# A change to a kernel

A Trainium2 kernel in Tile. Each change is traced through the code before it is run; then its result is given, and at the end why.

## The inputs

From the reference program:

~~~python
D_MODEL = 1024
BATCH = 1
SEQ = 256
DEPTH = 4
N_MIXERS = 4
N_S5_LAYERS = (DEPTH + 3) // 4
N_MLSTM_LAYERS = (DEPTH + 2) // 4
N_FOX_LAYERS = (DEPTH + 1) // 4
N_RWKV_LAYERS = DEPTH // 4
NORM_EPS = 1e-6
D_FF = 4 * D_MODEL
S5_GROUP_CH = 16
S5_GROUPS = D_MODEL // S5_GROUP_CH
S5_STATE = 64
S5_DT_MIN = 1e-3
S5_DT_MAX = 1e-1
M_HEADS = 8
M_V_DIM = D_MODEL // M_HEADS
M_QK_DIM = M_V_DIM // 2
M_CONV = 4
M_CHUNK = 64
M_NORM_EPS = 1e-6
ML_IN = 2 * M_HEADS * M_QK_DIM + 2 * M_HEADS * M_V_DIM + 2 * M_HEADS
F_HEAD_DIM = 64
F_HEADS = D_MODEL // F_HEAD_DIM
F_QBLOCK = 128
F_IN = 4 * F_HEADS * F_HEAD_DIM + F_HEADS
R_HEAD_DIM = 64
R_HEADS = D_MODEL // R_HEAD_DIM
R_DECAY_LORA = int(max(32, round(1.8 * D_MODEL ** 0.5 / 32) * 32))
R_AAA_LORA = int(max(32, round(1.8 * D_MODEL ** 0.5 / 32) * 32))
R_GATE_LORA = int(max(32, round(0.6 * D_MODEL ** 0.8 / 32) * 32))
R_LN_EPS = 64e-5
R_IN = 3 * D_MODEL + R_DECAY_LORA + R_AAA_LORA + R_GATE_LORA
~~~

The reference program's inputs, by name, type and shape:

~~~text
x: float32 [1, 256, 1024]
mlp_norm_g: float32 [4, 1024]
mlp_w_up: float32 [4, 1024, 4096]
mlp_w_down: float32 [4, 4096, 1024]
final_norm_g: float32 [1024]
s5_norm_g: float32 [1, 1024]
s5_a_re: float32 [1, 64, 64]
s5_a_im: float32 [1, 64, 64]
s5_log_dt: float32 [1, 64]
s5_b_re: float32 [1, 64, 64, 16]
s5_b_im: float32 [1, 64, 64, 16]
s5_c_re: float32 [1, 64, 16, 64]
s5_c_im: float32 [1, 64, 16, 64]
s5_d: float32 [1, 1024]
s5_w_glu: float32 [1, 1024, 2048]
s5_b_glu: float32 [1, 2048]
ml_norm_g: float32 [1, 1024]
ml_w_in: float32 [1, 1024, 3088]
ml_conv_w: float32 [1, 4, 1024]
ml_conv_b: float32 [1, 1024]
ml_b_i: float32 [1, 8]
ml_b_f: float32 [1, 8]
ml_head_g: float32 [1, 1024]
ml_w_out: float32 [1, 1024, 1024]
fox_norm_g: float32 [1, 1024]
fox_w_in: float32 [1, 1024, 4112]
fox_b_f: float32 [1, 16]
fox_w_out: float32 [1, 1024, 1024]
rw_norm_g: float32 [1, 1024]
rw_mu: float32 [1, 6, 1024]
rw_w_in: float32 [1, 1024, 3360]
rw_w0: float32 [1, 1024]
rw_w_up: float32 [1, 64, 1024]
rw_a0: float32 [1, 1024]
rw_a_up: float32 [1, 64, 1024]
rw_g_up: float32 [1, 160, 1024]
rw_k_k: float32 [1, 1024]
rw_k_a: float32 [1, 1024]
rw_r_k: float32 [1, 16, 64]
rw_ln_g: float32 [1, 1024]
rw_ln_b: float32 [1, 1024]
rw_w_out: float32 [1, 1024, 1024]
~~~

## The kernel

This version passes the check below. Parts that the changes do not touch are left out, as marked.

~~~python
from contextlib import ExitStack
import numpy as np
import concourse.bass as bass
import concourse.tile as tile
from concourse import mybir
F32 = mybir.dt.float32
F32R = mybir.dt.float32r
U8 = mybir.dt.uint8
AF = mybir.ActivationFunctionType
ALU = mybir.AluOpType
AX = mybir.AxisListType
PSUM = bass.MemoryType.PSUM
# ... lines 13 to 19 left out
        self.at = None
class Clock:
# ... lines 22 to 34 left out
    def box(a):
# ... lines 36 to 39 left out
        off, ps = a.bass_ap.offset, ap[0][0]
# ... lines 41 to 53 left out
        for w, xs in ((False, ins), (True, outs)):
# ... lines 55 to 137 left out
        ev.at = max(self.clock.mark, self.cur)
# ... lines 139 to 192 left out
class Trunk:
    def __init__(self, ctx, tc, i, o):
# ... lines 195 to 218 left out
        self.ident = self.const.tile([128, 128], F32, name="ident")
# ... lines 220 to 225 left out
    def ps(self, name="ps", tag=None):
        self.nps += 1
        return self.pp.tile([128, 512], F32, name=name, tag=tag or self.tags[self.nps % len(self.tags)])
# ... lines 229 to 246 left out
    def turn(self, out, in_, rows):
        ident = self.ident[rows, rows]
        if out.start_partition() == 0:
            self.nc.tensor.transpose(out, in_, ident)
        else:
            self.nc.tensor.matmul(out, in_, ident, start=True, stop=True)
# ... lines 253 to 258 left out
    def meansq(self):
# ... lines 260 to 265 left out
        ss = self.sm.tile([128, 2], F32, name="ss", tag="ss")
# ... lines 267 to 278 left out
    def turned(self, n, accs=False):
        ps = []
# ... lines 281 to 317 left out
        nc.scalar.copy(out=rb, in_=p[:, :T])
# ... lines 319 to 334 left out
    def lead(self, groups, xhl, out):
        nc = self.nc
        ps = [self.ps("pa") for _ in groups]
# ... lines 338 to 379 left out
    def resid(self, acc, tt, n, scale=None):
# ... lines 381 to 387 left out
    def tail(self, acc, last, scale=None, pool=None):
# ... lines 389 to 399 left out
        def add(tt, n):
# ... lines 401 to 453 left out
    def final(self):
# ... lines 455 to 458 left out
        for tt in range(2):
            for n in range(2):
                s = slice(n * 512, (n + 1) * 512)
# ... lines 462 to 468 left out
def s5(K):
    nc, i = K.nc, K.i
    od = Order(K, "s5")
    R = (slice(0, 64), slice(64, 128))
    with ExitStack() as st:
        P = lambda **k: st.enter_context(K.tc.tile_pool(**k))
        one = P(name="s51", bufs=1)
        dbl = P(name="s52", bufs=2)
        tt_, ts_, stt = nc.vector.tensor_tensor, nc.vector.tensor_scalar, nc.vector.scalar_tensor_tensor
        M, A, S = ALU.mult, ALU.add, ALU.subtract
# ... lines 479 to 487 left out
        braw = K.ev.tile([36, 512], F32, name="braw", tag="lo")
        nc.gpsimd.memset(braw, 0.0)
        for o in (0, 32):
            nc.sync.dma_start(out=braw[o:o + 4], in_=i["s5_b_glu"])
        bsel = K.ev.tile([36, 4, 128], F32, name="bsel", tag="lo")
# ... lines 493 to 498 stand in the diff
            return v[n]
        ar, ai = par[:, 0], par[:, 1]
        dt = new("dt")
        nc.scalar.activation(out=dt, in_=par[:, 2], func=AF.Exp)
        tt_(out=new("lr"), in0=dt, in1=ar, op=M)
        tt_(out=new("th"), in0=dt, in1=ai, op=M)
        nc.scalar.activation(out=new("mag"), in_=v["lr"], func=AF.Exp)
        nc.scalar.activation(out=new("mag4"), in_=v["lr"], func=AF.Exp, scale=4.0)
        big = 12582912.0
        ts_(out=new("k"), in0=v["th"], scalar1=float(0.5 / np.pi), scalar2=big, op0=M, op1=A)
        ts_(out=v["k"], in0=v["k"], scalar1=-big, scalar2=None, op0=A)
        r = v["th"]
        for c in (6.28125, 0.0019350051879882812, 3.019916050561733e-07):
            stt(out=r, in0=v["k"], scalar=-c, in1=r, op0=M, op1=A)
        ts_(out=r, in0=r, scalar1=3.1415925, scalar2=-3.1415925, op0=ALU.min, op1=ALU.max)
        nc.scalar.activation(out=new("ra"), in_=r, func=AF.Abs)
        ts_(out=v["ra"], in0=v["ra"], scalar1=-1.0, scalar2=float(np.pi / 2), op0=M, op1=A)
# ... lines 516 to 519 left out
        tt_(out=pw[:, 0, :, 0], in0=v["mag"], in1=v["cs"], op=M)
        tt_(out=pw[:, 1, :, 0], in0=v["mag"], in1=v["sn"], op=M)
        def tt_(out, in0, in1, op):
            for n in range(2 if len(out.shape) == 5 else 0):
                nc.vector.tensor_tensor(out=out[:, n], in0=in0[:, n], in1=in1[:, n], op=op)
            if len(out.shape) < 5:
                nc.vector.tensor_tensor(out=out, in0=in0, in1=in1, op=op)
        def cmul(o, a, b, t):
            tt_(out=o, in0=a[0], in1=b, op=M)
            tt_(out=t, in0=a[1], in1=b, op=M)
            tt_(out=o[:, 0], in0=o[:, 0], in1=t[:, 1], op=S)
            tt_(out=o[:, 1], in0=o[:, 1], in1=t[:, 0], op=A)
        ri = lambda f: (f(0), f(1))
        p1 = ri(lambda n: pw[:, n, :, 0])
        w2 = lambda a, n: a.unsqueeze(1).broadcast_to([128, 2, 32, n])
        cmul(pw[:, :, :, 1:2], ri(lambda n: w2(pw[:, n, :, 0:1], 1)), pw[:, :, :, 0:1], tmp[:, :, :, 0:1])
        cmul(pw[:, :, :, 2:], ri(lambda n: w2(pw[:, n, :, 1:2].broadcast_to([128, 32, 2]), 2)), pw[:, :, :, :2], tmp)
        tt_(out=new("inv"), in0=ar, in1=ar, op=M)
        tt_(out=new("i2"), in0=ai, in1=ai, op=M)
        tt_(out=v["inv"], in0=v["inv"], in1=v["i2"], op=A)
# ... lines 540 to 544 left out
        tt_(out=cr, in0=v["zr"], in1=ar, op=M)
        tt_(out=new("c2"), in0=p1[1], in1=ai, op=M)
        tt_(out=cr, in0=cr, in1=v["c2"], op=A)
        tt_(out=cr, in0=cr, in1=v["inv"], op=M)
        tt_(out=ci, in0=p1[1], in1=ar, op=M)
        tt_(out=v["c2"], in0=v["zr"], in1=ai, op=M)
        tt_(out=ci, in0=ci, in1=v["c2"], op=S)
        tt_(out=ci, in0=ci, in1=v["inv"], op=M)
        cmul(cp[:, :, :, 1:], ri(lambda n: w2(pw[:, n, :, :3], 3)), cp[:, :, :, 0:1].broadcast_to([128, 2, 32, 3]), ct)
        nc.gpsimd.tensor_tensor(out=dg[:, 0], in0=dg[:, 0], in1=dg[:, 1], op=M)
        rb = K.rstd_row(K.rstd())
        rm = K.ev.tile([128, 64, 4], F32, name="rm", tag="hi")
        rs = one.tile([128, 64], F32, name="rs")
# ... lines 558 to 568 left out
        bk = 1.5 * 2.0 ** 9
        ts_(out=ang, in0=r, scalar1=float(2 / np.pi), scalar2=None, op0=M)
        ts_(out=hi, in0=ang, scalar1=bk, scalar2=None, op0=A)
        ts_(out=hi, in0=hi, scalar1=-bk, scalar2=None, op0=A)
        for n, c in enumerate((6.28125, 0.0019350051879882812, 3.019916050561733e-07)):
            stt(out=lo, in0=hi, scalar=-c / 4, in1=lo if n else r, op0=M, op1=A)
        ts_(out=lo, in0=lo, scalar1=float(2 / np.pi), scalar2=None, op0=M)
# ... lines 576 to 579 left out
        Vv, win, wi, qq, ss_ = {}, {}, {}, {}, {}
        g3 = lambda a: a.unsqueeze(1).unsqueeze(4).broadcast_to(s4)
        b3 = lambda a: a.unsqueeze(3).broadcast_to(s4)
        evs = lambda: [Event() for _ in range(4)]
        kt_ev, in_ev, turn_ev, out_ev, scan_ev, y_ev, g_ev = [evs() for _ in range(7)]
        def turning(q):
            if q > 1:
                yield scan_ev[q - 2]
            gs = slice(8 * q, 8 * q + 8)
            f, turns = rot[:, 1, gs], rot[:, 0, gs]
            lon = dbl.tile([128, 8, 64], F32, name="lon", tag="lon", bufs=1)
            for g in range(8):
                at = lambda a: a[:, 8 * q + g:8 * q + g + 1]
                nc.scalar.activation(out=turns[:, g], in_=iota, func=AF.Copy, scale=at(hi))
                nc.scalar.activation(out=f[:, g], in_=iota, func=AF.Identity, scale=at(ang), bias=bigc)
                nc.scalar.activation(out=lon[:, g], in_=iota, func=AF.Copy, scale=at(lo))
            yield
            stt(out=f, in0=f, scalar=-big, in1=turns, op0=A, op1=S)
            tt_(out=f, in0=f, in1=lon, op=S)
# ... lines 599 to 602 left out
            nc.scalar.activation(out=c, in_=c, func=AF.Sin, scale=float(-2 * np.pi), bias=qpi)
            nc.scalar.activation(out=f, in_=f, func=AF.Sin, scale=float(-2 * np.pi))
            od.fire(turn_ev[q])
        def inmap(q):
            if q > 1:
                yield kt_ev[q - 2]
            gs = slice(8 * q, 8 * q + 8)
            e = dbl.tile(s4, F32, name="E", tag="E")
            cbd = cbds[q % 2]
            for g2 in range(2):
                nc.scalar.copy(out=cbd[R[g2], 0, :, g2], in_=bc[R[g2], 2, gs])
                nc.scalar.mul(cbd[R[g2], 1, :, g2], bc[R[g2], 3, gs], -1.0)
            skip = dbl.tile([64, 8, 2, 16], F32, name="skip", tag="skip")
            nc.gpsimd.tensor_tensor(out=skip, in0=dg[:, 0, gs].unsqueeze(3).broadcast_to([64, 8, 2, 16]),
                                    in1=hmask[:64].unsqueeze(1).unsqueeze(1).broadcast_to([64, 8, 2, 16]), op=M)
            t = dbl.tile(s4, F32, name="t4", tag="t4", bufs=1)
            bg = dbl.tile([128, 2, 8, 16], F32, name="bg", tag="bg", bufs=1)
            tt_(out=bg, in0=bc[:, :2, gs], in1=bc[:, 4, gs].unsqueeze(1).broadcast_to([128, 2, 8, 16]), op=M)
# ... lines 621 to 646 stand in the diff
            for g in range(8):
                for n in range(2):
                    nc.tensor.matmul(pk[:, g].rearrange("p a h -> p (a h)"), flat(e[:, n, g]),
                                     cbd[:, n, g].rearrange("p a h -> p (a h)"), start=(g + n == 0), stop=False)
            nc.tensor.matmul(pk.rearrange("p g a h -> p (g a h)"), K.ident[:64, :64], skip.rearrange("p g a h -> p (g a h)"),
                             start=False, stop=True)
            kt = dbl.tile([128, 8, 16], F32, name="kt", tag="kt")
            for g2 in range(2):
                nc.scalar.copy(out=kt[R[g2]], in_=pk[:, :, g2])
            od.fire(kt_ev[q])
            yield
            if q > 1:
                yield y_ev[q - 2]
            p = K.ps("wi").rearrange("p (j g h) -> p j g h", j=4, g=8)
            for j in range(4):
                nc.tensor.matmul(p[:, j].rearrange("p g h -> p (g h)"), sel[:, j], kt.rearrange("p g h -> p (g h)"),
                                 start=True, stop=True)
            wi[q] = dbl.tile([128, 8, 4, 16], F32, name="wi", tag="wi")
            nc.scalar.copy(out=wi[q], in_=p.rearrange("p j g h -> p g j h"))
        def outmap(q):
            if q > 1:
                yield y_ev[q - 2]
            gs = slice(8 * q, 8 * q + 8)
            o = Vv[q] = Vb[:, q % 2]
            t = dbl.tile(s4, F32, name="t4", tag="t4", bufs=1)
            tt_(out=o, in0=g3(pw[:, 0, gs]), in1=b3(bc[:, 2:4, gs]), op=M)
            tt_(out=t, in0=g3(pw[:, 1, gs]), in1=b3(bc[:, 2:4, gs]), op=M)
            tt_(out=o[:, 0], in0=o[:, 0], in1=t[:, 1], op=S)
            stt(out=o[:, 1], in0=o[:, 1], scalar=-1.0, in1=t[:, 0], op0=M, op1=S)
        def scan(q):
            yield in_ev[q]
            yield turn_ev[q]
            if q > 1:
# ... lines 680 to 686 stand in the diff
            t = dbl.tile([128, 2, 8, 64], F32, name="t", tag="t", bufs=1)
            c2, s2 = [a.unsqueeze(1).broadcast_to([128, 2, 8, 64]) for a in (c, s)]
            tt_(out=w, in0=qq[q], in1=c2, op=M)
            tt_(out=t, in0=qq[q], in1=s2, op=M)
            tt_(out=w[:, 0], in0=w[:, 0], in1=t[:, 1], op=A)
            tt_(out=w[:, 1], in0=w[:, 1], in1=t[:, 0], op=S)
            yield
            f = lambda a: a.rearrange("p g n -> p (g n)")
            for n in range(2):
                nc.vector.tensor_tensor_scan(out=f(t[:, n]), data0=f(dec), data1=f(w[:, n]), initial=0.0, op0=M, op1=A)
            ss = ss_[q] = dbl.tile([128, 2, 8, 65], F32, name="ss", tag="ss")
            nc.gpsimd.memset(ss[:, :, :, 0:1], 0.0)
            yield
            cmul(ss[:, :, :, 1:], (c2, s2), t, w)
            od.fire(scan_ev[q])
        def outputs(q):
            yield scan_ev[q]
            yield outs[q]
            yield ins[q]
            ss = ss_[q]
            p = K.ps("y").rearrange("p (g n) -> p g n", g=8)
            for g in range(8):
                for n in range(3):
                    for g2 in range(2):
                        a, b = (Vv[q][R[g2], n, g], ss[R[g2], n, g, :64]) if n < 2 else (wi[q][R[g2], g], x4[R[g2], 8 * q + g])
                        nc.tensor.matmul(p[R[g2], g], a.rearrange("p j h -> p (j h)"), b, start=(n == 0), stop=(n == 2))
            od.fire(y_ev[q])
            yield
            y = K.ev.tile([128, 8, 64], F32, name="y", tag="r")
            nc.scalar.activation(out=y, in_=p, func=AF.Gelu_apprx_tanh)
            bounce = K.dram.tile([128, 512], F32, name=f"s5_y{q}")
            nc.scalar.dma_start(out=bounce, in_=y.rearrange("p g n -> p (g n)"))
            ym = K.ev.tile([128, 2, 4, 64], F32, name="ym", tag="hi")
            nc.scalar.dma_start(out=ym.rearrange("p a j n -> p (a j) n"),
                                in_=bounce.rearrange("(a h) (g n) -> (h g) a n", h=16, n=64))
            yield
            for n in range(2):
                k = 2 * q + n
                nat = ym[:, n].rearrange("p j n -> p n j")
                nc.scalar.copy(out=gx[:, k].rearrange("p (n j) -> p n j", j=4), in_=nat)
                nc.scalar.copy(out=ghl[:, k, 0], in_=gx[:, k])
            yield
            for n in range(2):
                k = 2 * q + n
                tt_(out=ghl[:, k, 1], in0=gx[:, k], in1=ghl[:, k, 0].bitcast(F32), op=S)
            od.fire(g_ev[q])
        def bias(acc, r):
# ... lines 734 to 736 left out
        def gated(acc, r, tt):
            fs = slice(r * 512, (r + 1) * 512)
            z = K.ev.tile([128, 512], F32, name="z2", tag="s")
            z1 = K.ev.tile([128, 512], F32, name="z1", tag="r")
            nc.scalar.activation(out=z, in_=acc[2 * tt + 1], func=AF.Tanh, scale=0.5)
            stt(out=z1, in0=z, scalar=1.0, in1=acc[2 * tt], op0=A, op1=M)
            stt(out=K.h[tt][:, fs], in0=z1, scalar=0.5, in1=K.h[tt][:, fs], op0=M, op1=A)
        acc0, acc1 = K.accs(), []
        def glu0():
            yield bias_ev
            bias(acc0, 0)
# ... lines 748 to 761 left out
        def glu1():
            for ev in y_ev:
                yield ev
            acc1.extend([K.pp.tile([128, 512], F32, name=f"g{n}", tag=("ps", "pa")[n % 2]) for n in range(4)])
            bias(acc1, 1)
# ... lines 767 to 769 left out
        def pre():
            nc.scalar.copy(out=two_, in_=bsel)
            nc.scalar.copy(out=bhl, in_=braw)
            tt_(out=bhl[32:36], in0=braw[32:36], in1=bhl[32:36].bitcast(F32), op=S)
        tt_(out=rm, in0=rb.rearrange("p (n s) -> p n s", s=4), in1=smask.unsqueeze(1).broadcast_to([128, 64, 4]), op=M)
# ... lines 775 to 815 left out
def fox(K):
    nc, i = K.nc, K.i
    od = Order(K, "fox")
    with ExitStack() as st:
        P = lambda **k: st.enter_context(K.tc.tile_pool(**k))
        one = P(name="fx1", bufs=1)
        dbl = P(name="fx2", bufs=2)
# ... lines 823 to 828 left out
        bias = [one.tile([128, 16, 128], F32, name="bias0"), one.tile([128, 16, T], F32, name="bias1")]
# ... lines 830 to 835 left out
        def gates(pf):
# ... lines 837 to 865 left out
        def v_evac(k, p):
            nc.scalar.activation(out=v[:, k // 2, (k % 2) * 512:(k % 2 + 1) * 512], in_=p, func=AF.Identity,
                                 scale=rh[:, k // 2:k // 2 + 1])
        def attend(qk, pair, j):
# ... lines 870 to 880 left out
            for e_ in range(2):
# ... lines 882 to 885 left out
                rs = dbl.tile([128, 2], F32, name="rs", tag="rs", bufs=4)
                for tt in range(2):
                    o, n = 128 * tt, 128 * (tt + 1)
                    nc.vector.tensor_tensor_reduce(out=p[:, o:o + n], in0=sc[e_][:, o:o + n], in1=bias[tt][:, hd, :n],
                                                   scale=1.0, scalar=-3.0e38, op0=ALU.add, op1=ALU.max,
# ... lines 891 to 976 left out
        K.tail(acc, last, pool=P(name="fx3", bufs=2))
def mlstm(K):
    nc, i = K.nc, K.i
    od = Order(K, "mlstm")
    V = VEC
    with ExitStack() as st:
        P = lambda **k: st.enter_context(K.tc.tile_pool(**k))
        one = P(name="ml1", bufs=1)
        dbl = P(name="ml2", bufs=2)
# ... lines 986 to 1005 left out
        def gates(pf):
# ... lines 1007 to 1042 left out
        def conv(b, p):
# ... lines 1044 to 1048 left out
            for j in range(2):
                ft = 2 * b + j
                w = lambda n: K.vecs[:, cw + n * KT + ft:cw + n * KT + ft + 1]
                nc.scalar.activation(out=a[:, j], in_=zp[:, j, :T], func=AF.Identity, scale=w(0),
                                     bias=K.vecs[:, cb + ft:cb + ft + 1])
# ... lines 1054 to 1084 left out
        def outp(b):
# ... lines 1086 to 1090 left out
            yn = dbl.tile([128, 2, 2, 128], F32, name="yn", tag="yn")
# ... lines 1092 to 1113 left out
            py = K.ps("py")
# ... lines 1115 to 1165 left out
        K.tail(acc, last, pool=P(name="ml3", bufs=2))
def rwkv(K):
    nc, i = K.nc, K.i
    od = Order(K, "rwkv")
    V = VEC
    SHAPE4 = [128, 4, 4, 64]
    R = (slice(0, 64), slice(64, 128))
    with ExitStack() as st:
        P = lambda **k: st.enter_context(K.tc.tile_pool(**k))
        one = P(name="rw1", bufs=1)
        dbl = P(name="rw2", bufs=2)
        col = lambda n, c: K.vecs[:, V[n] + c:V[n] + c + 1]
# ... lines 1178 to 1214 left out
        bk, bkT = [None] * 4, [None] * 4
        prod, bv = [None] * 4, [None] * 4
        sv = one.tile([128, 2, 2, 4, 4, 64], F32, name="sv")
# ... lines 1218 to 1224 left out
        yn, rbm, Yt = [None] * 2, [None] * 2, [None] * 2
# ... lines 1226 to 1228 left out
        bank = lambda n, k: K.pacc.tile([128, 512], F32, name=n, tag=f"acc{k}")
        u3 = lambda t: t.rearrange("p a c t -> p (a c) t")
        def k_part(b, xk):
            hf, ps0 = b // 2, slice(2 * (b % 2), 2 * (b % 2) + 2)
            bk[b] = one.tile([128, 2, 4, 2, 64], F32, name="bk", tag="bk", bufs=5)
            t4 = lambda n, **k: K.ev.tile([128, 2, 4, 64], F32, name=n, **k)
            flat = lambda t: t.rearrange("p a c t -> p (a c t)")
# ... lines 1236 to 1242 left out
            for j in range(2):
                js = slice(j * T, (j + 1) * T)
# ... lines 1245 to 1248 left out
            for j in range(2):
                js = slice(j * T, (j + 1) * T)
# ... lines 1251 to 1262 left out
            pk = out[0]
            pk4 = pk.rearrange("p (a c t) -> p a c t", a=2, c=4)
            kr = t4("kr", tag="lo")
            for j in range(2):
                nc.scalar.activation(out=flat(kr)[:, j * T:(j + 1) * T], in_=pk[:, j * T:(j + 1) * T], func=AF.Identity,
                                     scale=col("rw_k_k", 2 * b + j))
# ... lines 1269 to 1271 left out
            for j in range(2):
                nc.scalar.activation(out=km[:, j], in_=tha[:, j], func=AF.Identity, scale=dcol(16, 2 * b + j),
                                     bias=dcol(24, 2 * b + j))
            nc.vector.tensor_tensor(out=km, in0=km, in1=pk4, op=ALU.mult)
            for e in range(2):
                nc.vector.tensor_tensor(out=bk[b][R[e], :, :, 1 - e], in0=km[R[e]], in1=E2[R[e]], op=ALU.mult)
            tmp["km", b] = km
            def rest():
                yield WAIT
                pn = K.ps("pn", "ps")
                nc.tensor.matmul(pn, bones, flat(sq), start=True, stop=True)
                rn = t4("rn", tag="s")
                nc.vector.tensor_scalar(out=flat(rn), in0=pn, scalar1=1e-24, scalar2=None, op0=ALU.max)
                nc.scalar.activation(out=rn, in_=rn, func=AF.Ln)
                nc.scalar.activation(out=rn, in_=rn, func=AF.Exp, scale=-0.5)
                yield WAIT
                nc.vector.tensor_tensor(out=kr, in0=kr, in1=rn, op=ALU.mult)
                nc.vector.scalar_tensor_tensor(out=tha, in0=tha, scalar=1.0, in1=kr, op0=ALU.add, op1=ALU.mult)
                for e in range(2):
                    nc.vector.scalar_tensor_tensor(out=X[hf][R[e], e, ps0, :, :64], in0=kr[R[e]], scalar=-1.0,
                                                   in1=E1[R[e], :, :, :64], op0=ALU.mult, op1=ALU.mult)
                    nc.vector.scalar_tensor_tensor(out=bk[b][R[e], :, :, e], in0=tha[R[e]], scalar=0.5, in1=E2[R[e]],
# ... lines 1294 to 1297 left out
        def r_part(b, xr):
            hf, ps0 = b // 2, slice(2 * (b % 2), 2 * (b % 2) + 2)
# ... lines 1300 to 1303 left out
            for e in range(2):
                nc.vector.tensor_tensor(out=X[hf][R[e], e, ps0, :, 64:], in0=pr[R[e]], in1=E1[R[e], :, :, 1:], op=ALU.mult)
            prod[b] = km
            for j in range(2):
                nc.vector.scalar_tensor_tensor(out=prod[b][:, j], in0=pr[:, j], scalar=col("rw_r_k", 2 * b + j), in1=km[:, j],
# ... lines 1309 to 1311 left out
        def v_part(b, xv):
            hf, p0 = b // 2, 2 * (b % 2)
            out = []
            yield from K.projN(two(i["rw_v"], b), xv, out)
            vt = K.ev.tile([128, 2, 4, 64], F32, name="vt", tag="s")
            nc.scalar.copy(out=vt.rearrange("p a c t -> p (a c t)"), in_=out[0])
            def rest():
# ... lines 1319 to 1331 stand in the diff
                od.fire(v_ev[b])
                yield GO
            od.spawn(f"v{b}", rest())
        def inner(hf):
            yield ready[hf]
            for ev in kks[2 * hf:2 * hf + 2]:
# ... lines 1338 to 1341 left out
            for p in range(4):
                ms = [bank(f"m{hf}", 2 * (p % 2) + e).rearrange("p (c t) -> p c t", c=4) for e in range(2)]
                for c in range(4):
                    for e in range(2):
                        nc.tensor.matmul(ms[e][:, c], bk[2 * hf + p // 2][R[e], p % 2, c].rearrange("p a t -> p (a t)"),
                                         x[R[e], e, p, c], start=True, stop=True)
                for e in range(2):
                    m = ms[e]
                    kr, br = R[1 - e], R[e]
                    nc.scalar.copy(out=ar[br, p], in_=m[br, :, :64])
                    nc.vector.tensor_tensor(out=x[kr, e, p], in0=m[kr], in1=mask[kr].unsqueeze(1).broadcast_to([64, 4, 128]),
                                            op=ALU.mult)
                    nc.scalar.copy(out=rb_[br, p], in_=m[br, :, 64:])
                yield WAIT if p % 2 else GO
            for e in range(2):
                nc.gpsimd.affine_select(out=u3(rb_)[R[e]], in_=u3(rb_)[R[e]], pattern=[[0, 16], [1, 64]],
# ... lines 1358 to 1361 left out
            for q in range(4):
# ... lines 1363 to 1365 left out
                else:
                    nc.vector.scalar_tensor_tensor(out=cp, in0=src, scalar=m, in1=cp, op0=ALU.mult, op1=ALU.add)
            ad = K.dram.tile([16, 8, 16, 16], F32, name=f"rw_a{hf}")
            yield WAIT
            nc.scalar.dma_start(out=ad.rearrange("s d u t -> d s (u t)"), in_=cp.rearrange("p u t -> p (u t)"))
            blk = one.tile([128, 16, 16], F32, name="blk")
            yield WAIT
# ... lines 1373 to 1385 stand in the diff
            pd = one.tile([128, 16, 16], F32, name="pd", tag="pd")
            nc.gpsimd.memset(yx, 0.0)
            nc.gpsimd.memset(yx.rearrange("p c m t -> p (c m t)")[:, ::33], 1.0)
            yield WAIT
            for t in range(1, 16):
                nc.vector.tensor_tensor(out=pd[:, :t, :t], in0=yb[:, :t, :t],
                                        in1=blk[:, :t, t].unsqueeze(1).broadcast_to([128, t, t]), op=ALU.mult)
                nc.vector.tensor_reduce(out=yb[:, :t, t], in_=pd[:, :t, :t], axis=AX.X, op=ALU.add)
# ... lines 1394 to 1403 left out
            for g in range(2):
                aus.append(dbl.tile([128, 8, 64], F32, name="au", tag="zs", bufs=3))
                nc.vector.tensor_tensor(out=aus[g], in0=u3(ar)[:, 8 * g:8 * g + 8],
                                        in1=mask_a.unsqueeze(1).broadcast_to([128, 8, 64]), op=ALU.mult)
# ... lines 1408 to 1411 left out
            nc.vector.tensor_tensor(out=Xu.rearrange("p u (q t) -> p u q t", q=4),
                                    in0=cmp[:, :, 1].unsqueeze(2).broadcast_to([128, 16, 4, 16]),
                                    in1=mask_d.unsqueeze(1).unsqueeze(3).broadcast_to([128, 16, 4, 16]), op=ALU.mult)
            for q in range(4):
                nc.scalar.activation(out=Yu[:, :, 16 * q:16 * q + 16], in_=cmp[:, :, 0], func=AF.Copy,
                                     scale=mask_d[:, q:q + 1])
            yield WAIT
            for g in range(2):
                us = slice(8 * g, 8 * g + 8)
                au = aus[g]
                z = bank(f"z{hf}", 2 * hf).rearrange("p (u t) -> p u t", u=8)
                for u in range(8):
                    for e in range(2):
                        nc.tensor.matmul(z[R[e], u], au[R[e], u], Xu[R[e], 8 * g + u], start=True, stop=True)
                zs = dbl.tile([128, 8, 64], F32, name="zs", tag="zs", bufs=3)
                nc.scalar.copy(out=zs, in_=z)
                yield WAIT
                dx_ = bank(f"dx{hf}", 2 * hf + 1).rearrange("p (u t) -> p u t", u=8)
                dy = bank(f"dy{hf}", 2 * hf).rearrange("p (u t) -> p u t", u=8)
                for u in range(8):
                    for e in range(2):
                        nc.tensor.matmul(dx_[R[e], u], Yu[R[e], 8 * g + u], zs[R[e], u], start=True, stop=True)
                for u in range(8):
                    for e in range(2):
                        nc.tensor.matmul(dy[R[e], u], zs[R[e], u], Yu[R[e], 8 * g + u], start=True, stop=True)
                nc.vector.tensor_tensor(out=Xu[:, us], in0=Xu[:, us], in1=dx_, op=ALU.add)
                nc.vector.tensor_tensor(out=Yu[:, us], in0=Yu[:, us], in1=dy, op=ALU.add)
                yield GO
            yield WAIT
            z = bank(f"z2{hf}", 2 * hf).rearrange("p (u t) -> p u t", u=16)
# ... lines 1442 to 1462 left out
        def over():
# ... lines 1464 to 1470 left out
            for c in range(4):
# ... lines 1472 to 1484 left out
                nc.scalar.copy(out=s8(0, c), in_=b8(b3[R[0]]))
                nc.vector.tensor_copy(out=s8(1, c), in_=b8(b3[R[1]]))
                yield WAIT
                if c < 3:
                    b4 = bk8("b4", 0)
                    for hf, p, e in pairs:
                        nc.tensor.matmul(b4[R[e], 4 * hf + p], bkT[2 * hf + p // 2][:, e, p % 2, c], sv[:, hf, e, p, c], start=True, stop=True)
                    eb = eL[:, :, c].unsqueeze(2).broadcast_to([128, 8, 64])
                    sn = K.ev.tile([128, 8, 64], F32, name="sc", tag="s")
                    src = b4
                    if sc is not None:
                        nc.vector.tensor_tensor(out=sc, in0=sc, in1=b4, op=ALU.add)
                        src = sc
                    for e in range(2):
                        nc.vector.tensor_tensor(out=s8(e, c + 1), in0=b8(src[R[e]]), in1=b8(eb[R[e]]), op=ALU.mult)
# ... lines 1500 to 1502 left out
                for hf, p, e in pairs:
                    nc.tensor.matmul(b2[R[e], 4 * hf + p], rbm[hf][R[e], p, c], sv[R[e], hf, e, p, c], start=False, stop=(hf * 4 + p == 7))
                od.spawn(f"n{c}", norm(c, b2))
                yield WAIT
        def norm(c, b2):
# ... lines 1508 to 1512 left out
            rs = dbl.tile([128, 8], F32, name="rs", tag="rs")
            nb = dbl.tile([128, 8], F32, name="nb", tag="nb")
            nc.vector.tensor_scalar(out=rs, in0=mv[:, :, 1], scalar1=64e-5, scalar2=None, op0=ALU.add)
            K.rsqrt(rs, rs)
            yield WAIT
            nc.vector.scalar_tensor_tensor(out=nb, in0=mv[:, :, 0], scalar=-1.0, in1=rs, op0=ALU.mult, op1=ALU.mult)
            for p in range(8):
                nc.scalar.activation(out=yn[p // 4][:, p % 4, c], in_=b2[:, p], func=AF.Identity, scale=rs[:, p:p + 1],
                                     bias=nb[:, p:p + 1])
# ... lines 1522 to 1524 left out
        gates = [None] * 4
        def gate():
            yield g_ev
            gup = [one.tile([128, D], F32, name="gup", tag="bk", bufs=5) for _ in range(2)]
# ... lines 1529 to 1531 left out
            for b in range(4):
                pg = K.ps("pg", "ps")
                for j in range(2):
                    fs = slice((2 * b + j) * 128, (2 * b + j + 1) * 128)
                    nc.tensor.matmul(pg[:, j * T:(j + 1) * T], gup[0][:, fs], sg[0], start=True, stop=False)
                    nc.tensor.matmul(pg[:, j * T:(j + 1) * T], gup[1][:32, fs], sg[1], start=False, stop=True)
                gates[b] = xm[:, b // 2, 4 * (b % 2):4 * (b % 2) + 2]
                nc.scalar.copy(out=gates[b], in_=pg.rearrange("p (a t) -> p a t", a=2))
                yield GO
        def outp(b):
            hf = b // 2
            yield y_ev
# ... lines 1544 to 1561 stand in the diff
            yield WAIT
            if not acc:
                acc.extend(K.accs())
            if b < 3:
                yield from K.down(acc, two(i["rw_out"], b), hi, lo, b == 0, False)
            else:
                last.extend((two(i["rw_out"], b), hi, lo))
        def main():
# ... lines 1570 to 1572 left out
            nc.scalar.activation(out=tw[R[0]], in_=out[0][R[0], :T], func=AF.Tanh)
# ... lines 1574 to 1576 left out
            nc.scalar.copy(out=tw[R[1]], in_=out[0][R[0], :T])
# ... lines 1578 to 1591 left out
            for n, t in enumerate(sg):
                rows = t.shape[0]
                nc.scalar.activation(out=t, in_=out[0][:rows, n * T:(n + 1) * T], func=AF.Tanh, scale=0.5)
                nc.vector.tensor_scalar(out=t, in0=t, scalar1=0.5, scalar2=0.5, op0=ALU.mult, op1=ALU.add)
            od.fire(g_ev)
        od.spawn("m", main(), 2)
        for hf in range(2):
# ... lines 1599 to 1608 left out
for _n, _c in (("mlp_norm_g", 32), ("fox_norm_g", 8), ("fox_b_f", 1),
               ("ml_norm_g", 8), ("ml_conv_w", 32), ("ml_conv_b", 8), ("ml_b_if", 1), ("ml_head_g", 8),
               ("rw_norm_g", 8), ("rw_mu", 48), ("rw_w0", 8), ("rw_a0", 8), ("rw_k_a", 8), ("rw_k_k", 8), ("rw_r_k", 8),
               ("rw_ln_g", 8), ("rw_ln_b", 8)):
# ... lines 1613 to 1615 left out
def _pk(a):
    a = np.asarray(a)
    a = a.reshape(-1, a.shape[-1] // 128, 128)
    return a.transpose(2, 0, 1).reshape(128, -1)
def _col(a):
    c = np.zeros((128, 1), np.float32)
    c[:a.size, 0] = np.asarray(a).ravel()
    return c
def _layA(w):
    w = np.asarray(w)
# ... lines 1626 to 1629 left out
    return np.ascontiguousarray(w.reshape(KT, 128, n, 128).transpose(2, 1, 0, 3).reshape(n, 128, D))
def _layB(w):
    return np.ascontiguousarray(np.asarray(w).reshape(-1, 128, D))
def layout(inp):
    a = {}
    a["x"] = np.ascontiguousarray(np.asarray(inp["x"]).reshape(2, 128, D))
    a["ident"] = np.eye(128, dtype=np.float32)
    a["mlp_up"] = np.stack([_layA(w) for w in np.asarray(inp["mlp_w_up"])])
    a["mlp_dn"] = np.stack([_layB(w) for w in np.asarray(inp["mlp_w_down"])])
    a["final_g"] = np.ascontiguousarray(inp["final_norm_g"])
    w = np.asarray(inp["fox_w_in"])[0]
# ... lines 1641 to 1644 left out
    a["fox_out"] = _layB(np.asarray(inp["fox_w_out"])[0])
    w = np.asarray(inp["ml_w_in"])[0]
# ... lines 1647 to 1651 left out
    a["ml_out"] = _layB(np.asarray(inp["ml_w_out"])[0])
    bif = np.zeros(128, np.float32)
    bif[:8], bif[32:40] = np.asarray(inp["ml_b_i"])[0], np.asarray(inp["ml_b_f"])[0]
    cols = {"ml_norm_g": _pk(inp["ml_norm_g"]), "ml_conv_w": _pk(np.asarray(inp["ml_conv_w"])[0]),
            "ml_conv_b": _pk(inp["ml_conv_b"]), "ml_b_if": bif[:, None], "ml_head_g": _pk(inp["ml_head_g"])}
    w = np.asarray(inp["rw_w_in"])[0]
# ... lines 1658 to 1660 left out
    nw, na = np.asarray(inp["rw_w_up"]).shape[1], np.asarray(inp["rw_a_up"]).shape[1]
    a["rw_wl"], a["rw_al"] = _layA(w[:, c0:c0 + nw])[0], _layA(w[:, c0 + nw:c0 + nw + na])[0]
    a["rw_gl"] = _layA(w[:, c0 + nw + na:])
    a["rw_up"] = np.concatenate([np.asarray(inp["rw_w_up"])[0], np.asarray(inp["rw_a_up"])[0]], 0)
    a["rw_g_up"] = np.ascontiguousarray(np.asarray(inp["rw_g_up"])[0])
    a["rw_out"] = _layB(np.asarray(inp["rw_w_out"])[0])
    s, t = np.arange(128)[:, None] % 64, np.arange(64)[None, :]
    ma = (s // 32 == t // 32) & (s % 32 < 16) & (t % 32 >= 16)
    bo = np.arange(128)[:, None] // 64 == np.arange(128)[None, :] // 64
    md = s // 16 == np.arange(4)[None, :]
    a["rw_cst"] = np.concatenate([s < t, s <= t, ma, bo, md], 1).astype(np.float32)
    for n in ("norm_g", "mu", "w0", "a0", "k_a", "k_k", "ln_g", "ln_b"):
        cols["rw_" + n] = _pk(inp["rw_" + n])
    cols["rw_r_k"] = _pk(np.asarray(inp["rw_r_k"]).reshape(1, D))
# ... lines 1675 to 1680 stand in the diff
    gph = lambda t: pair(t).transpose(1, 2, 0, 3).reshape(128, 32, 16)
    ng = np.repeat(np.asarray(inp["s5_norm_g"])[0].reshape(64, 1, 16), 64, 1)
    a["s5_bc"] = np.stack([gph(np.asarray(inp["s5_b_re"])[0]), gph(np.asarray(inp["s5_b_im"])[0]),
                           gph(np.asarray(inp["s5_c_re"])[0].transpose(0, 2, 1)),
                           gph(np.asarray(inp["s5_c_im"])[0].transpose(0, 2, 1)), gph(ng)], 1)
    dg = np.zeros((2, 4, 16, 64), np.float32)
    for n, t in enumerate(("s5_d", "s5_norm_g")):
        dg[n, 0] = np.asarray(inp[t])[0].reshape(64, 16).T
    a["s5_dg"] = np.ascontiguousarray(dg.reshape(2, 64, 32, 2).transpose(1, 0, 2, 3))
    g2, s, hh = [v.ravel() for v in np.meshgrid(np.arange(2), np.arange(4), np.arange(16), indexing="ij")]
    same = (g2[:, None] == g2) & (hh[:, None] == hh)
    sel = [same & (s[:, None] == j - 3 + s) for j in range(4)]
    a["s5_cst"] = np.concatenate(sel + [s[:, None] == 3 - np.arange(4), hh[:, None] == np.arange(16),
                                          np.broadcast_to(np.arange(64), (128, 64))], 1).astype(np.float32)
    a["s5_b_glu"] = np.ascontiguousarray(np.asarray(inp["s5_b_glu"])[0].reshape(4, 512))
    a["s5_bsel"] = np.repeat(1.0 * (np.arange(36)[:, None] % 32 == np.arange(4))[:, :, None], 128, 2).astype(np.float32)
    w = np.asarray(inp["s5_w_glu"])[0].reshape(4, 8, 2, 16, 2 * D).transpose(0, 2, 3, 1, 4).reshape(KT, 128, 2, 2, 512)
    a["s5_w_glu"] = np.ascontiguousarray(w.transpose(3, 0, 1, 2, 4).reshape(2, KT, 128, D))
    cols |= {"mlp_norm_g": _pk(inp["mlp_norm_g"]), "fox_norm_g": _pk(inp["fox_norm_g"]), "fox_b_f": _col(inp["fox_b_f"])}
# ... lines 1700 to 1724 left out
        K = Trunk(ctx, tc, i, o)
        for s, after in zip(stages, stages[1:] + [None]):
# ... lines 1727 to 1731 left out
def kernel(**inputs):
# ... lines 1733 to 1736 left out
    for name, a in layout(inputs).items():
        a = np.ascontiguousarray(a)
# ... lines 1739 to 1745 left out
~~~

## The check

Each version is built for the chip and then run in the instruction-level simulator with its race detector on. The run must end, and the outputs must be finite and agree with the reference within bounds. A version can fail by a data race, a semaphore race, a deadlock, NaN or inf, wrong values, a read of memory that it has not written, or a refusal by the build. The simulator fills memory that was never written with NaN and refuses most reads of bytes that still belong to an earlier tile. Tile gives a tile its slot at its first write; tiles of one tag take their slots in the order in which the code first writes them, while other ready work may be reordered; a deadlock over slots is found when the kernel is built.

## Change 1, to the kernel above

~~~diff
--- before.py
+++ after.py
@@ -493,6 +493,8 @@
         nc.sync.dma_start(out=bsel, in_=i["s5_bsel"])
         x4 = one.tile([128, 32, 64], F32, name="x4")
         nc.sync.dma_start(out=x4, in_=i["s5_x"])
+        x4b = one.tile([128, 16, 64], F32, name="x4b")
+        nc.sync.dma_start(out=x4b, in_=i["s5_xb"])
         v = {}
         def new(n):
             v[n] = one.tile([128, 32], F32, name="v_" + n)
@@ -621,26 +623,29 @@
             cmul(e, ri(lambda n: g3(cp[:, n, gs])), b3(bg), t)
             yield
             tt_(out=x4[:, gs], in0=x4[:, gs], in1=rs.unsqueeze(1).broadcast_to([128, 8, 64]), op=M)
+            xs = slice(4 * q, 4 * q + 4)
+            tt_(out=x4b[:, xs], in0=x4b[:, xs], in1=rs.unsqueeze(1).broadcast_to([128, 4, 64]), op=M)
             yield
             flat = lambda a: a.rearrange("p s h -> p (s h)")
-            w = win[q] = dbl.tile([128, 2, 8, 64], F32, name="win", tag="win")
+            w = win[q] = dbl.tile([128, 2, 4, 128], F32, name="win", tag="win")
             for n in range(2):
-                p = K.ps("et").rearrange("p (g s) -> p g s", g=8)
-                for g in range(8):
-                    for g2 in range(2):
-                        K.turn(p[R[g2], g], flat(e[R[g2], n, g]), R[g2])
+                p = K.ps("et").rearrange("p (m c) -> p m c", m=4)
+                for m in range(4):
+                    nc.tensor.transpose(p[:, m], e[:, n, 2 * m:2 * m + 2].rearrange("p g s h -> p (g s h)"), K.ident)
                 nc.scalar.copy(out=w[:, n], in_=p)
                 yield
             if q > 1:
                 yield scan_ev[q - 2]
             qq[q] = dbl.tile([128, 2, 8, 64], F32, name="qq", tag="qq")
-            for n in range(2):
-                p = K.ps("q").rearrange("p (g n) -> p g n", g=8)
-                for g in range(8):
-                    for g2 in range(2):
-                        nc.tensor.matmul(p[R[g2], g], win[q][R[g2], n, g], x4[R[g2], 8 * q + g], start=True, stop=True)
-                nc.scalar.copy(out=qq[q][:, n], in_=p)
-                if n:
+            for a in range(2):
+                p = K.ps("q").rearrange("p (k m n) -> p k m n", k=2, m=4)
+                for m in range(4):
+                    for n in range(2):
+                        for g2 in range(2):
+                            x = x4[R[a], 8 * q + 2 * m + a] if g2 == a else x4b[R[a], 4 * q + m]
+                            nc.tensor.matmul(p[R[g2], n, m], win[q][R[a], n, m, R[g2]], x, start=True, stop=True)
+                nc.scalar.copy(out=qq[q].rearrange("p k (m a) n -> p k m a n", a=2)[:, :, :, a], in_=p)
+                if a:
                     od.fire(in_ev[q])
                 yield
             pk = K.ps("kt")[:64, :256].rearrange("p (g a h) -> p g a h", g=8, a=2)
@@ -680,7 +685,7 @@
                 yield y_ev[q - 2]
             gs = slice(8 * q, 8 * q + 8)
             c, s = rot[:, 0, gs], rot[:, 1, gs]
-            dec = dbl.tile([128, 8, 64], F32, name="dec", tag="dec")
+            dec = dbl.tile([128, 8, 64], F32, name="dec", tag="dec", bufs=1)
             nc.scalar.copy(out=dec, in_=v["mag4"][:, gs].unsqueeze(2).broadcast_to([128, 8, 64]))
             nc.gpsimd.memset(dec[:, :, 0:1], 0.0)
             w = dbl.tile([128, 2, 8, 64], F32, name="w", tag="w", bufs=1)
@@ -1319,13 +1324,15 @@
                 yield WAIT
                 pb = K.ps("pb", "ps")
                 nc.tensor.matmul(pb, bones, prod[b].rearrange("p a c t -> p (a c t)"), start=True, stop=True)
-                pv = K.ps("pv", "ps").rearrange("p (a c t) -> p a c t", a=2, c=4)
+                pv = K.ps("pv", "ps").rearrange("p (a d e t) -> p a d e t", a=2, d=2, e=2)
                 for a in range(2):
-                    for c in range(4):
-                        for e in range(2):
-                            K.turn(pv[R[1 - e], a, c], vt[R[e], a, c], R[e])
+                    for d in range(2):
+                        nc.tensor.transpose(pv[:, a, d].rearrange("p e t -> p (e t)"),
+                                            vt[:, a, 2 * d:2 * d + 2].rearrange("p c t -> p (c t)"), K.ident)
                 for e in range(2):
-                    nc.scalar.copy(out=sv[R[1 - e], hf, e, p0:p0 + 2], in_=pv[R[1 - e]])
+                    for f in range(2):
+                        nc.scalar.copy(out=sv[R[1 - e], hf, e, p0:p0 + 2].rearrange("p a (d f) t -> p a d f t", f=2)[:, :, :, f],
+                                       in_=pv[R[f], :, :, e])
                 bv[b] = prod[b].rearrange("p a c t -> p a (c t)")
                 nc.vector.tensor_tensor(out=prod[b].rearrange("p a c t -> p (a c t)"), in0=pb,
                                         in1=vt.rearrange("p a c t -> p (a c t)"), op=ALU.mult)
@@ -1373,13 +1380,12 @@
             nc.scalar.dma_start(out=blk, in_=ad.rearrange("s d u t -> (d u) s t"))
             for b in (2 * hf, 2 * hf + 1):
                 bkT[b] = one.tile([128, 2, 2, 4, 64], F32, name="bkT", tag="bk", bufs=5)
-                for e in range(2):
-                    t = bank(f"bt{hf}", 2 * hf + e).rearrange("p (u t) -> p u t", u=8)
-                    for p in range(2):
-                        for c in range(4):
-                            nc.tensor.transpose(t[:, p * 4 + c], bk[b][R[e], p, c].rearrange("p a t -> p (a t)"),
-                                                K.ident[R[e], R[e]])
-                    nc.scalar.copy(out=bkT[b][:, e], in_=t.rearrange("p (a c) t -> p a c t", a=2))
+                for p in range(2):
+                    t = bank(f"bt{hf}", 2 * hf + p).rearrange("p (c e t) -> p c e t", c=4, e=2)
+                    for c in range(4):
+                        nc.tensor.transpose(t[:, c].rearrange("p e t -> p (e t)"),
+                                            bk[b][:, p, c].rearrange("p a t -> p (a t)"), K.ident)
+                    nc.scalar.copy(out=bkT[b][:, :, p].rearrange("p e c t -> p c e t"), in_=t)
                     yield GO
             yx = K.ev.tile([128, 16, 2, 16], F32, name="yx", tag="r")
             yb, xb = yx[:, :, 0], yx[:, :, 1]
@@ -1544,18 +1550,22 @@
             yield gate_ev
             if b:
                 yield out_ev[b - 1]
-            py = K.ps("py", "ps").rearrange("p (a c t) -> p a c t", a=2, c=4)
+            py = K.ps("py", "ps").rearrange("p (a d e t) -> p a d e t", a=2, d=2, e=2)
             for a in range(2):
-                for c in range(4):
-                    for e in range(2):
-                        K.turn(py[R[e], a, c], yn[hf][R[e], 2 * (b % 2) + a, c], R[e])
+                for d in range(2):
+                    nc.tensor.transpose(py[:, a, d].rearrange("p e t -> p (e t)"),
+                                        yn[hf][:, 2 * (b % 2) + a, 2 * d:2 * d + 2].rearrange("p c t -> p (c t)"), K.ident)
             y = K.ev.tile([128, 512], F32, name="y", tag="r")
+            y6 = y.rearrange("p (a d f t) -> p a d f t", a=2, d=2, f=2)
             for j in range(2):
                 js = slice(j * T, (j + 1) * T)
-                nc.vector.scalar_tensor_tensor(out=y[:, js], in0=py[:, j].rearrange("p c t -> p (c t)"),
-                                               scalar=col("rw_ln_g", 2 * b + j), in1=bv[b][:, j], op0=ALU.mult, op1=ALU.add)
-                nc.vector.scalar_tensor_tensor(out=y[:, js], in0=y[:, js], scalar=col("rw_ln_b", 2 * b + j),
-                                               in1=gates[b][:, j], op0=ALU.add, op1=ALU.mult)
+                for e in range(2):
+                    for f in range(2):
+                        nc.scalar.activation(out=y6[R[e], j, :, f], in_=py[R[f], j, :, e], func=AF.Identity,
+                                             scale=col("rw_ln_g", 2 * b + j)[R[e]], bias=col("rw_ln_b", 2 * b + j)[R[e]])
+            nc.vector.tensor_tensor(out=y, in0=y, in1=bv[b].rearrange("p a t -> p (a t)"), op=ALU.add)
+            nc.vector.tensor_tensor(out=y.rearrange("p (a t) -> p a t", a=2), in0=y.rearrange("p (a t) -> p a t", a=2),
+                                    in1=gates[b], op=ALU.mult)
             hi = K.ev.tile([128, 512], F32R, name="hi", tag="hi")
             lo = K.ev.tile([128, 512], F32R, name="lo", tag="lo")
             K.split(hi, lo, y)
@@ -1675,6 +1685,9 @@
     pair = lambda t: np.asarray(t).reshape((32, 2) + np.asarray(t).shape[1:])
     x = np.asarray(inp["x"]).reshape(64, 4, 32, 2, 16)
     a["s5_x"] = np.ascontiguousarray(x[:, ::-1].transpose(3, 1, 4, 2, 0).reshape(128, 32, 64))
+    x = x.reshape(64, 4, 16, 2, 2, 16)
+    x = np.stack([x[:, ::-1, :, 0, 1], x[:, ::-1, :, 1, 0]])
+    a["s5_xb"] = np.ascontiguousarray(x.transpose(0, 2, 4, 3, 1).reshape(128, 16, 64))
     gp = lambda t: np.ascontiguousarray(pair(t).transpose(1, 2, 0).reshape(128, 32))
     ldt = np.repeat(np.asarray(inp["s5_log_dt"])[0][:, None], 64, 1)
     a["s5_par"] = np.stack([gp(np.asarray(inp["s5_a_re"])[0]), gp(np.asarray(inp["s5_a_im"])[0]), gp(ldt)], 1)
~~~

### Trace

1. The hunks in order.
- s5 setup: new SBUF tile `x4b` [128,16,64] in pool `one`, loaded from `s5_xb`.
- `inmap`: scales `x4b[:, xs]` by `rs`; `win` becomes [128,2,4,128]; bank "et" takes four full transposes per n; bank "q" is indexed by `a`, with matmuls from rows `R[a]` into `R[g2]`; strided copy into `qq`.
- `scan`: tag "dec" goes to `bufs=1`.
- `v_part`: `pv` takes four full transposes; four copies into `sv`.
- `inner`: banks `acc{2*hf+p}` take full transposes; copy into `bkT[b][:, :, p]`.
- `outp`: `py` takes full transposes; four activations per j into `y6`, then add `bv`, multiply `gates`.
- `layout`: builds `s5_xb`.

2. Layout of `s5_xb`. `x` is (n 64, s 4, pair 32, g2 2, h 16). The reshape splits pair = 2M + a: (n, s, M 16, a, g2, h). The stack gives index 0 = (a=0, g2=1) and index 1 = (a=1, g2=0), shape (2, n, s, M, h). `transpose(0, 2, 4, 3, 1)` gives (a, s, h, M, n), hence [128,16,64]. So `x4b[R[a], M]` holds pair 2M+a, half 1−a, with s reversed as in `x4`. `s5_x` is formed before `x` is rebound. `kernel` loops over `layout(inputs).items()`; the declaring lines are left out.

3. Scaling `x4b`. The DMA writes the whole tile first. q = 0..3 scales columns 0:4, 4:8, 8:12, 12:16, each once, ahead of the matmuls of that q. Does `rs`, made for `x4`, suit `x4b`? Its source is `rm = rb[p, n, s] * smask[p, s]`, and `smask` is `s[:, None] == 3 - np.arange(4)`, a function of s only, not of g2. Both tiles have partitions (half, s, h). The lines reducing `rm` to `rs` are left out; the printed inputs are the same on both halves. The group-dependent norm gain enters through `bg`, not `rs`.

4. Bank "et". `cmul` indexes `o[:, 0]`, `g3` broadcasts [128,2,8,4,16], so `e[:, n, 2m:2m+2]` is 128 × 128 contiguous. The transpose puts (a, s, h) on partitions and (g2, state) on columns: `win[(a,s,h), n, m, (g2,state)] = e[(g2,state), n, 2m+a, s, h]`. Four outputs of 128 fp32 fill 512 columns, one bank, starting at partition 0. The Trainium skill, "PSUM — Partial Sum Buffer", notes that four 128×128 transposes packed into one bank are fine because nothing accumulates. `win` stays 2·512·4 = 4096 bytes.

5. Bank "q" values. The old product was `qq[R[g2], n, g] = win[R[g2], n, g].T @ x4[R[g2], 8q+g]`. Now lhsT is `win[q][R[a], n, m, R[g2]]`, the weights of group 2m+a, half g2, with contraction on partitions `R[a]`.
- q=0, a=0, m=0, g2=0: `x4[R[0], 0]`, pair 0, half 0, as required.
- g2=1: `x4b[R[0], 0]`, pair 0, half 1.
- q=1, a=1, m=2, g2=0: `x4b[R[1], 6]`, pair 13 = 8+4+1, half 0.
- q=3, a=1, m=3, g2=1: `x4[R[1], 31]`, pair 31, half 1.
Both operands start on the same partition. All of [128,2,4,64] is written. The copy sends p[k, m] to group 2m+a, three free dims on each side. `in_ev` fires after a=1, when both parities are written.

6. Bank "q" collisions. Could two row tiles write one bank? The same PSUM page warns that different row tiles may not access one bank at the same time, while different column tiles may. Each `K.ps("q")` tile is taken inside `for a`, and every matmul into it reads rows `R[a]`: one row tile, two column tiles. The a=0 and a=1 tiles are separate tiles; if they share a slot, the second follows the ScalarE copy of the first. Each matmul is `start=True, stop=True`; clearing bits leaves neighbouring data intact.

7. `dec` with one slot. Does it deadlock? `scan(q)` writes `dec` before its first `yield`; its last readers are the two `tensor_tensor_scan` in the next segment. Tags "w" and "t" already have `bufs=1`, are written in the same segment as `dec`, and live longer, until `cmul(ss..., t, w)`. So `scan(q)` must already follow `scan(q-1)` on VectorE. The new wait is on ScalarE and GpSimd: the `dec` copy waits for scan(q−1)'s scans. These need `w` of q−1, from `qq[q-1]` and `rot`, whose ScalarE writes are traced before scan(q−1) through `in_ev` and `turn_ev`. No ScalarE work behind the `dec` copy feeds those scans, so no cycle forms. Space: `x4b` adds 16·64·4 = 4096 bytes, `dec` returns 2048; net 2048 bytes per partition. The total cannot be formed from the printed lines.

8. `v_part`. The old result was `sv[R[1-e], hf, e, p0+a, c][t, ch] = vt[(e,ch), a, c, t]`. Now `pv[(f,t), a, d, e, ch] = vt[(e,ch), a, 2d+f, t]`. The copy writes c = 2d+f from `pv[R[f], :, :, e]`, which matches. For (e,f) = (0,0) the read starts at partition 0 and the write at 64; for (1,1) the reverse. Is a shifted ScalarE copy from PSUM legal? Each operand takes partitions from its own dim 0 with its own start address, per the Trainium skill's "SBUF — State Buffer"; the count is 64 on both sides, starts 0 or 64. `nc.scalar.copy(out=tw[R[1]], in_=out[0][R[0], :T])` is the same form. All four copies run on ScalarE, so the bank has one reading engine.

9. `bkT`. Old: `bkT[(a,t), e, p, c, ch] = bk[(e,ch), p, c, a, t]`. New: `t[(a,t), c, e, ch]` is the same element, and the destination view "p c e t" lines up. Both halves of `bk[b]` are written by `k_part`: slot `1 - e` first and slot `e` in `rest`. Banks `2*hf+p` are the same tags as `2*hf+e`, with the same count of tiles and yields. p=0,1 covers `bkT` entirely.

10. `outp`. Old: `py[(e,·), a, c]` is the transpose of `yn[R[e], ·, c]`, so `yn` has (e,t) on partitions. The new input has columns (f,ch), giving `py[(f,ch), a, d, e, t]`. The activation writes `y6[R[e], j, d, f, t] = py[(f,ch), j, d, e, t]`, which is y[(e,ch), j, c=2d+f, t]. Old arithmetic: (py·g + bv + b)·gate. New: (py·g + b + bv)·gate, equal up to rounding. All of `y` is written by eight activations before the VectorE add. `bv[b]` views contiguous `prod[b]`, so "(a t)" merges; both VectorE inputs start at partition 0.

11. Scale and bias partitions. For e≠f, `in_` starts on `R[f]` in PSUM while scale, bias and output start on `R[e]` in SBUF. Lane i reads channel i of head e and gain row e·64+i, the right value. The start-partition comparison in the Trainium skill's "VectorE: DVE Perf Modes" concerns SBUF inputs of VectorE instructions; here the two SBUF pointers agree with each other and the output. For ScalarE with a shifted PSUM input plus pointers, the Trainium skill does not say, so this point stays open as a build risk.

12. Weighing. No certain fault appears in the printed lines. Possible ones, in order met: SBUF overflow from 2048 net bytes, then refusal of the shifted activation in step 11. The riskiest new access is the cross-half matmul into bank "q", closed by `p = K.ps("q")` standing inside `for a in range(2)` with operands on `R[a]` only. The forecast is a pass.

Verdict before the run: it passes the check (chance of passing: 70 in 100).

### Result

The version passed the check. It also gave the right result on a Trainium2 chip.

## Why change 1 passed

A near version failed with a data race:

~~~text
PsumBankConflict: PSUM bank conflict (core 0): PE WRITE(q_322) and the earlier PE WRITE(q_322) both use PSUM bank 7, partitions 0-31, and nothing orders them: the earlier instruction is PE instruction #11 and engine PE is only synchronized with PE instructions through #9. PSUM collision: two Tensor Engine matmuls from different row tiles (stationary operands at SBUF partitions 0 and 64, tiling mode 64x64) write the same PSUM bank quadrant (partitions 0-63 and 0-63) without ordering. The PE array runs different row tiles of one tiling mode concurrently; on trn2 this is NRT error 1004 (PSUM_COLLISION) at 4 or more fp32 columns per matmul and silently wrong sums at 1-2 columns.
[cut]
~~~

From that version to this one (the hunks that bear on the fault; 2 others are left out):

~~~diff
--- before.py
+++ after.py
@@ -494,4 +494,6 @@
         x4 = one.tile([128, 32, 64], F32, name="x4")
         nc.sync.dma_start(out=x4, in_=i["s5_x"])
+        x4b = one.tile([128, 16, 64], F32, name="x4b")
+        nc.sync.dma_start(out=x4b, in_=i["s5_xb"])
         v = {}
         def new(n):
@@ -622,4 +624,6 @@
             yield
             tt_(out=x4[:, gs], in0=x4[:, gs], in1=rs.unsqueeze(1).broadcast_to([128, 8, 64]), op=M)
+            xs = slice(4 * q, 4 * q + 4)
+            tt_(out=x4b[:, xs], in0=x4b[:, xs], in1=rs.unsqueeze(1).broadcast_to([128, 4, 64]), op=M)
             yield
             flat = lambda a: a.rearrange("p s h -> p (s h)")
@@ -634,12 +638,13 @@
                 yield scan_ev[q - 2]
             qq[q] = dbl.tile([128, 2, 8, 64], F32, name="qq", tag="qq")
-            for n in range(2):
-                p = K.ps("q").rearrange("p (g n) -> p g n", g=8)
-                for g in range(8):
-                    for g2 in range(2):
-                        nc.tensor.matmul(p[R[g2], g], win[q][R[g % 2], n, g // 2, R[g2]], x4[R[g % 2], 8 * q + g // 2 * 2 + g2],
-                                         start=True, stop=True)
-                nc.scalar.copy(out=qq[q][:, n], in_=p)
-                if n:
+            for a in range(2):
+                p = K.ps("q").rearrange("p (k m n) -> p k m n", k=2, m=4)
+                for m in range(4):
+                    for n in range(2):
+                        for g2 in range(2):
+                            x = x4[R[a], 8 * q + 2 * m + a] if g2 == a else x4b[R[a], 4 * q + m]
+                            nc.tensor.matmul(p[R[g2], n, m], win[q][R[a], n, m, R[g2]], x, start=True, stop=True)
+                nc.scalar.copy(out=qq[q].rearrange("p k (m a) n -> p k m a n", a=2)[:, :, :, a], in_=p)
+                if a:
                     od.fire(in_ev[q])
                 yield
@@ -710,5 +714,5 @@
                 for n in range(3):
                     for g2 in range(2):
-                        a, b = (Vv[q][R[g2], n, g], ss[R[g2], n, g, :64]) if n < 2 else (wi[q][R[g % 2], g // 2 * 2 + g2], x4[R[g % 2], 8 * q + g // 2 * 2 + g2])
+                        a, b = (Vv[q][R[g2], n, g], ss[R[g2], n, g, :64]) if n < 2 else (wi[q][R[g2], g], x4[R[g2], 8 * q + g])
                         nc.tensor.matmul(p[R[g2], g], a.rearrange("p j h -> p (j h)"), b, start=(n == 0), stop=(n == 2))
             od.fire(y_ev[q])
@@ -1680,6 +1684,9 @@
     cols["rw_r_k"] = _pk(np.asarray(inp["rw_r_k"]).reshape(1, D))
     pair = lambda t: np.asarray(t).reshape((32, 2) + np.asarray(t).shape[1:])
-    x = np.asarray(inp["x"]).reshape(64, 4, 16, 2, 2, 16)
-    a["s5_x"] = np.ascontiguousarray(x[:, ::-1].transpose(3, 1, 5, 2, 4, 0).reshape(128, 32, 64))
+    x = np.asarray(inp["x"]).reshape(64, 4, 32, 2, 16)
+    a["s5_x"] = np.ascontiguousarray(x[:, ::-1].transpose(3, 1, 4, 2, 0).reshape(128, 32, 64))
+    x = x.reshape(64, 4, 16, 2, 2, 16)
+    x = np.stack([x[:, ::-1, :, 0, 1], x[:, ::-1, :, 1, 0]])
+    a["s5_xb"] = np.ascontiguousarray(x.transpose(0, 2, 4, 3, 1).reshape(128, 16, 64))
     gp = lambda t: np.ascontiguousarray(pair(t).transpose(1, 2, 0).reshape(128, 32))
     ldt = np.repeat(np.asarray(inp["s5_log_dt"])[0][:, None], 64, 1)
~~~

The weak point was bank "q". After the full transposes, `win[q]` holds group 2m+a on partitions `R[a]`, so both output halves `R[g2]` are fed from either row tile. The near version kept one `K.ps("q")` tile per n and read `win[q][R[g % 2], n, g // 2, R[g2]]`. By those lines g=0 (rows 0-63) and g=1 (rows 64-127), both with g2=0, wrote partitions 0-63 of one bank. That fits the message: "stationary operands at SBUF partitions 0 and 64", on `q_322`, bank 7. Each output has 64 columns, above the message's threshold of 4.

The rule comes from the message: different row tiles of one tiling mode must not write one bank quadrant unordered. The Trainium skill's "PSUM — Partial Sum Buffer" measures this per bank × quadrant, but its AWS quote is wider, per bank. The original loop paired rows `R[g2]` with output `R[g2]`, so the row tiles stayed in separate quadrants.

Here `p = K.ps("q")` stands inside `for a in range(2)`, and both operands are read on `R[a]`. `x4b` supplies the other half there. The near version's "y" matmuls with `wi[q][R[g % 2], ...]` likely carried the same conflict (not run); this version uses `R[g2]` throughout that loop.

The trace in hindsight. Step 6 decided it: one row tile per "q" tile. Step 7 is false in "writes `dec` before its first `yield`": the write follows `yield in_ev[q]`, `yield turn_ev[q]` and, for q > 1, `yield y_ev[q - 2]`; it precedes only the first bare `yield`. The finding of no cycle stands. The result settles both open doubts: the net 2048 bytes fit, and the shifted activation of step 11 builds and is right on the chip. Left-out lines carried step 2 (input declaration), step 3 (the binding of `smask`, the reduction to `rs`) and step 4 (the shape `s4`).

To carry over. When half-height transposes are merged into full 128×128 ones, list for each following 64-row matmul its operand start partition and its output partitions. Check that no PSUM tile has one quadrant written unordered from two row tiles of one tiling mode.
